# A change to a kernel

A Trainium2 kernel in Tile. Each change is traced through the code before it is run; then its result is given, and at the end why.

## The inputs

From the reference program:

~~~python
D_MODEL = 1024
BATCH = 1
SEQ = 128
DEPTH = 2
DEC_BATCH = 1
DEC_SEQ = 512
PAST_LEN = 128
GRID_W = 64
N_EVEN = (DEPTH + 1) // 2
N_ODD = DEPTH // 2
EPS = 1e-6
ROPE_BASE = 10000.0
Q_BLOCK = 128
F32 = jnp.float32
MLA_HEADS = 8
MLA_NOPE = 64
MLA_ROPE = 32
MLA_QK = MLA_NOPE + MLA_ROPE
MLA_V = 64
Q_LORA = 384
KV_LORA = 256
GDN_HEADS = 8
GDN_DK = 64
GDN_DV = 64
GDN_CONV = 3
GDN_CHUNK = 64
MLSTM_HEADS = 8
MLSTM_DK = 64
MLSTM_DV = 128
MLSTM_CHUNK = 64
D_FF = -(-8 * D_MODEL // (3 * 256)) * 256
EVEN_SIZES = (Q_LORA, KV_LORA, MLA_ROPE, GDN_HEADS * GDN_DK, GDN_HEADS * GDN_DK,
              GDN_HEADS * GDN_DV, GDN_HEADS * GDN_DV, 2 * GDN_HEADS, 2 * GDN_HEADS)
EVEN_IN = sum(EVEN_SIZES)
EVEN_MIX = MLA_HEADS * MLA_V + GDN_HEADS * GDN_DV
GDN_CONV_CH = GDN_HEADS * (2 * GDN_DK + GDN_DV)
ODD_SIZES = (MLSTM_HEADS * MLSTM_DK, MLSTM_HEADS * MLSTM_DK, MLSTM_HEADS * MLSTM_DV,
             MLSTM_HEADS * MLSTM_DV, 4 * MLSTM_HEADS)
~~~

The reference program's inputs, by name, type and shape:

~~~text
x_prompt: float32 [1, 128, 1024]
x_sample: float32 [1, 512, 1024]
c: float32 [1, 1024]
c_ctx: float32 [1024]
cache_mla_ckv: float32 [1, 1, 128, 256]
cache_mla_krope: float32 [1, 1, 128, 32]
state_gdn: float32 [1, 1, 2, 8, 64, 64]
state_mlstm_C: float32 [1, 1, 2, 8, 64, 128]
state_mlstm_n: float32 [1, 1, 2, 8, 64]
state_mlstm_m: float32 [1, 1, 2, 8]
norm_mix: float32 [2, 1024]
norm_ffn: float32 [2, 1024]
w_ada: float32 [2, 1024, 6144]
b_ada: float32 [2, 6144]
w_ffn_in: float32 [2, 1024, 5632]
w_ffn_out: float32 [2, 2816, 1024]
w_even_in: float32 [1, 1024, 2752]
w_even_out: float32 [1, 1024, 1024]
mla_q_a_norm: float32 [1, 384]
mla_kv_a_norm: float32 [1, 256]
w_mla_uq: float32 [1, 384, 768]
w_mla_ukv: float32 [1, 256, 1024]
mla_q_norm: float32 [1, 96]
mla_k_norm: float32 [1, 96]
gdn_conv: float32 [1, 3, 1536]
gdn_a_log: float32 [1, 2, 8]
gdn_dt_bias: float32 [1, 2, 8]
gdn_out_norm: float32 [1, 64]
w_odd_in: float32 [1, 1024, 3104]
w_odd_out: float32 [1, 1024, 1024]
mlstm_gate_bias: float32 [1, 4, 8]
mlstm_out_norm: float32 [1, 1024]
~~~

## The kernel

This version passes the check below. Parts that the changes do not touch are left out, as marked.

~~~python
from contextlib import ExitStack, nullcontext
import numpy as np
import concourse.bass as bass
import concourse.tile as tile
from concourse import mybir
F32 = mybir.dt.float32
F32R = mybir.dt.float32r
AF = mybir.ActivationFunctionType
ALU = mybir.AluOpType
AX = mybir.AxisListType
PSUM = bass.MemoryType.PSUM
DRAM = bass.MemoryType.DRAM
P = 128
# ... lines 14 to 27 left out
POOLED = [("even", u) for u in (18, 19, 20, 21)]
GRB = 3
WA = 2
FFG = [4, 4, 3]
# ... lines 32 to 38 left out
def _consts():
# ... lines 40 to 46 left out
    inv = (1.0 / (np.float32(10000.0) ** (np.arange(0, 16, 2, dtype=np.float32) / np.float32(16)))).astype(np.float32)
    ar = rows.astype(np.float32)[:, None] * inv
    ac = cols.astype(np.float32)[:, None] * inv
    ang = np.concatenate([ar, ar, ac, ac], axis=-1)
    cos = np.ones((P, 6, 32), np.float32)
    sin = np.zeros((P, 6, 32), np.float32)
    cos[:, 1:5] = np.cos(ang).reshape(4, P, 32).transpose(1, 0, 2)
    sn = np.sin(ang).reshape(4, P, 2, 2, 8).copy()
    sn[:, :, :, 0] *= -1
    sin[:, 1:5] = sn.reshape(4, P, 32).transpose(1, 0, 2)
    groups = {
        "consts": [
            ("ident", np.eye(P)),
            ("ones", np.ones((P, P))),
            ("mhalf", np.full((P, 40), -0.5)),
        ],
        "conste": [
            ("mf", same & (s <= t)),
            ("mb", same & (s >= t)),
            ("ms", same),
            ("ch0", (s < 64) & (t >= 0)),
            ("ch1", (s >= 64) & (t >= 0)),
            ("m64f", p64 <= t64),
            ("m64b", p64 >= t64),
            ("ml64", t64 < p64),
# ... lines 72 to 77 stand in the diff
            ("sin", sin.reshape(P, -1)),
        ],
        "consto": [
            ("uf", s <= t),
            ("ub", s >= t),
            ("bigf", np.where(s <= t, 0.0, BIG)),
            ("bigb", np.where(s >= t, 0.0, BIG)),
# ... lines 85 to 87 left out
    for gn, parts in groups.items():
# ... lines 89 to 92 left out
        r[gn] = np.concatenate([a.astype(np.float32) for _, a in parts], axis=1)
    return r
SLOT = np.array([0, 2, 4, 6, 1, 3, 5, 7])
def _fm(v):
    v = np.asarray(v)
    return v.reshape(-1, P).T
def _bc(v):
    v = np.asarray(v).reshape(1, -1)
    return np.broadcast_to(v, (P, v.shape[1]))
def _prep(inp):
    g = {k: np.asarray(v) for k, v in inp.items()}
# ... lines 104 to 110 stand in the diff
    cond[:, :, 0] = _fm(g["c"][0])
    cond[:, :, 1] = _fm(g["c_ctx"])
    d["cond"] = cond
    d["w_ada"] = g["w_ada"].reshape(2, KD, P, 6144)
    dup = lambda v: np.concatenate([v, v])
    wq96 = np.ones((P, 2), f)
    wq96[:64, 0] = g["mla_q_norm"][0][:64]
    wq96[:64, 1] = g["mla_k_norm"][0][:64]
    conv = g["gdn_conv"][0].T.reshape(12, P, 3).transpose(1, 0, 2).reshape(P, 36)
    parts = [
        ("nmix", np.concatenate([_fm(g["norm_mix"][l]) for l in range(2)], 1)),
        ("nffn", np.concatenate([_fm(g["norm_ffn"][l]) for l in range(2)], 1)),
        ("bada", np.concatenate([_fm(g["b_ada"][l]) for l in range(2)], 1)),
# ... lines 124 to 140 left out
    d["params"] = np.concatenate(parts and [a for _, a in parts], axis=1)
    def units(w):
        K, N = w.shape
        return w.reshape(K // P, P, N // P, P).transpose(2, 1, 0, 3)
    we = g["w_even_in"][0]
    cq, ckv, kr, gq, gk, gv, gz, ga, gb = np.split(we, np.cumsum([384, 256, 32, 512, 512, 512, 512, 16])[:], axis=1)
    sl = lambda a: a.reshape(DM, 2, 8)[:, :, SLOT].reshape(DM, 16)
    small = np.concatenate([kr, sl(ga), sl(gb), np.zeros((DM, 64), f)], axis=1)
    d["w_even"] = units(np.concatenate([small, cq, ckv, gk, gq, gv, gz], axis=1))
    d["w_eout"] = units(g["w_even_out"][0])
    d["w_uq"] = g["w_mla_uq"][0].reshape(3, P, 768)
    ukv = g["w_mla_ukv"][0].reshape(256, 8, 2, 64).transpose(0, 2, 1, 3).reshape(2, P, 1024)
    d["w_ukv"] = ukv
    wo = g["w_odd_in"][0]
    q, k, v, o, gates = np.split(wo, np.cumsum([512, 512, 1024, 1024]), axis=1)
    gates = np.concatenate([gates, np.zeros((DM, 96), f)], axis=1)
    d["w_odd"] = units(np.concatenate([gates, q, k, v, o], axis=1))
    d["w_oout"] = units(g["w_odd_out"][0])
    for l in range(2):
        wi = g["w_ffn_in"][l]
        gu = units(wi)
        d[f"w_fi{l}"] = np.stack([gu[:NF], gu[NF:]], axis=1)
        d[f"w_fo{l}"] = units(g["w_ffn_out"][l])
    d["cckv"] = g["cache_mla_ckv"][0, 0].T.reshape(2, P, P).transpose(1, 0, 2)
    d["ckr"] = g["cache_mla_krope"][0, 0]
    sg = g["state_gdn"][0, 0].reshape(2, 4, 2, 64, 64).transpose(2, 3, 0, 1, 4).reshape(P, 2, 4, 64)
    d["s0"] = sg
    C = np.concatenate([g["state_mlstm_C"][0, 0], g["state_mlstm_n"][0, 0][..., None]], axis=-1)
    d["c0"] = C.reshape(2, 4, 2, 64, 129).transpose(2, 3, 0, 1, 4).reshape(P, 2, 4, 129)
# ... lines 170 to 178 left out
def _finish(r):
    y = r["yT"].reshape(P, KD, T).transpose(1, 0, 2).reshape(DM, T)
    ys = np.ascontiguousarray(y[:, :TS].T)[None]
    yp = np.ascontiguousarray(y[:, TS:].T)[None]
    ckv = np.ascontiguousarray(r["nckv"].transpose(1, 0, 2).reshape(256, P).T)[None, None]
    kr = np.ascontiguousarray(r["nkr"])[None, None]
    un = lambda a: np.ascontiguousarray(a.reshape(2, 64, 2, 4, -1).transpose(2, 3, 0, 1, 4).reshape(1, 1, 2, 8, 64, -1))
    gd = un(r["ngdn"])
    C = un(r["nC"])
    return (yp, ys, ckv, kr, gd, np.ascontiguousarray(C[..., :128]), np.ascontiguousarray(C[..., 128]),
            np.ascontiguousarray(r["nm"].reshape(1, 1, 2, 8)))
class K:
    def __init__(s, nc, tc, I, O, es, dbg=None):
        s.nc, s.tc, s.I, s.O, s.es = nc, tc, I, O, es
        s.dbg = dbg or {}
        s.n = 0
        s.flip, s.sp, s.turn, s.gate, s.raws = False, None, 0, None, 0
        s.base = s.pool("base", 1)
        s.w = s.pool("w", 1)
        s.pa = s.pool("pa", 1, space=PSUM).tile([P, 512], F32, name="pa")
        s.pe = es.enter_context(ExitStack())
        s.banks(3)
        s.plan, s.parts, s.gen = [], [], None
        s.dr = s.pool("dr", 1, space=DRAM)
        s.groups = {}
        s.load_consts("consts", s.base)
        pr = s.params = s.base.tile([P, I["params"].shape[1]], F32, name="params")
        nc.sync.dma_start(pr, I["params"])
    def pool(s, name, bufs, es=None, **kw):
        if s.flip and "space" not in kw:
            kw["side"] = "left" if kw.get("side") == "right" else "right"
        if "space" not in kw or kw["space"] == PSUM:
            kw.setdefault("reuse_waits", "tile")
        return (es or s.es).enter_context(s.tc.tile_pool(name=name, bufs=bufs, **kw))
    def load_consts(s, gn, pool):
        t = s.groups[gn] = pool.tile(list(s.I[gn].shape), F32, name=gn)
        s.nc.sync.dma_start(t, s.I[gn])
    def c(s, n):
        gn, o, w = CONST_COLS[n]
        return s.groups[gn][:, o:o + w]
# ... lines 219 to 228 left out
    def mm(s):
        assert s.singles == 3
        return s.ps.tile([P, 2, 512], F32, name=s.nm("mm"), tag="mm", bufs=2)
    def p1(s):
        return s.ps.tile([P, 512], F32, name=s.nm("p1"), tag="p1", bufs=s.singles)
    def bank(s):
        s.turn = (s.turn + 1) % 5
        return (s.mm()[:, 0] if s.turn % 2 else s.p1())[:, :320]
    def t(s, pool, shape, tag, bufs, dt=F32):
        return pool.tile(shape, dt, name=s.nm(tag), tag=tag, bufs=bufs)
# ... lines 239 to 243 left out
    def cut(s, raw, hi, lo, eng=None):
        s.nc.scalar.copy(hi, raw)
        (eng or s.nc.vector).tensor_tensor(lo, raw, hi.bitcast(F32), op=ALU.subtract)
    def plain(s, key, src, shape):
        raw = s.t(s.w, shape, "wr", WR)
        s.nc.sync.dma_start(raw, src)
        yield 2
# ... lines 251 to 293 left out
    def wload(s, key, upto=None):
        s.feed(upto)
        _, k, hi, lo = s.parts.pop(0)
# ... lines 297 to 303 left out
    def chained(s, key, op, nk, P1, P5, U2, P2, U3, P3, P4):
        A, C, B = s.bank(), s.bank(), s.bank()
        for b, o, onto, read in (("B11", A, False, P1), ("T1", C, False, P5), ("T2", A, True, U2), ("B21", B, False, P2),
                                 ("T3", A, True, U3), ("B22", C, True, P3), ("T4", A, True, P4)):
# ... lines 308 to 331 left out
    def together(s, keys, op, nk, evac, between):
        with s.tc.issue_after(s.sqs[0].ins), s.tc.issue_after(s.sqs[1].ins):
            ws = [s.wload(k, len(keys) - i) for i, k in enumerate(keys)]
        for n in range(2):
# ... lines 336 to 340 left out
            if n == 0:
                last = s.last
# ... lines 343 to 359 left out
            nc.tensor.matmul(ps[:, j:j + 1], acc[:, j * P:(j + 1) * P], s.c("ones")[:, 0:1], start=True, stop=True)
# ... lines 361 to 371 left out
        nc.tensor.matmul(rb[:, 0, :512], s.c("ones"), dg[:, 0:4, :], start=True, stop=True)
        nc.tensor.matmul(rb[:, 1, :128], s.c("ones"), dg[:, 4, :], start=True, stop=True)
        return rb
    def norm_mod(s, xs, sw, sh, hi, lo, pool, own=False):
# ... lines 376 to 386 left out
    def split(s, full, hi, lo, eng=None):
        a = s.nc.scalar.copy(hi, full)
        b = (eng or s.nc.vector).tensor_tensor(lo, full, hi.bitcast(F32), op=ALU.subtract)
        s.last = a, b
# ... lines 391 to 417 left out
        for _ in range(n):
# ... lines 419 to 464 left out
    def tail(s, keys, op, nk, X, gate, norm=None):
# ... lines 466 to 487 left out
    def ffn(s, l, X, norm, ef, nxt=None):
        nc = s.nc
        n2 = lambda a: a.rearrange("p (n c) -> p n c", n=2)
        with ExitStack() as es:
# ... lines 492 to 495 left out
            tmp = lambda tag: s.t(late[0], [P, 320], tag, 1)
# ... lines 497 to 565 left out
def ffn_order():
# ... lines 567 to 571 left out
    for i, n in enumerate(FFG):
        last = i == len(FFG) - 1
        f0 = f
        for _ in range(n):
# ... lines 576 to 586 left out
class Norm:
    def __init__(s, k, X, sw, sh, pool, work, name):
        s.k, s.X, s.sw, s.sh, s.work = k, X, sw, sh, work
        s.b = k.pool(name, 1, work, side="right")
        s.acc, s.rb = {}, {}
        s.init(pool)
# ... lines 593 to 610 left out
            nc.tensor.matmul(ps[:, j:j + 1], s.acc[n][:, a:a + P], k.c("ones")[:, 0:1], start=True, stop=True)
# ... lines 612 to 623 left out
        nc.tensor.matmul(rb[:, :320], k.c("ones"), dg, start=True, stop=True)
# ... lines 625 to 632 left out
    def put(s, n):
# ... lines 634 to 643 left out
        s.k.last = u, v
class NormF(Norm):
# ... lines 646 to 654 left out
    def put(s, n):
# ... lines 656 to 680 left out
        def tmp():
# ... lines 682 to 708 left out
def body(nc, tc, I, O, dbg=None):
# ... lines 710 to 714 left out
        X, norm, e0 = even_mixer(s)
# ... lines 716 to 719 left out
        X, norm, e1 = odd_mixer(s, X, norm, x1, xw)
# ... lines 721 to 725 left out
def even_mixer(s):
    nc, I, O = s.nc, s.I, s.O
# ... lines 728 to 734 left out
    with ExitStack() as es:
# ... lines 736 to 745 left out
        Bg = [s.t(Bp, [P, 32, 64], f"B{i}", 1) for i in range(3)]
# ... lines 747 to 751 left out
        with ExitStack() as en:
# ... lines 753 to 776 left out
            def modulated(k0, k1):
                nc.vector.scalar_tensor_tensor(swm[:, k0:k1], in0=s.vec(0, 1)[:, k0:k1], scalar=1.0,
                                               in1=s.p("nmix")[:, k0:k1].unsqueeze(2).to_broadcast([P, k1 - k0, 2]), op0=ALU.add, op1=ALU.mult)
                for k in range(k0, k1):
                    eng = nc.gpsimd if k % 2 else nc.vector
                    for i, (a, b) in enumerate(((0, TS), (TS, T))):
                        eng.tensor_scalar(xs[k][:, a:b], xs[k][:, a:b], swm[:, k, i:i + 1], shm[:, k, i:i + 1], op0=ALU.mult, op1=ALU.add)
                    last = s.split(xs[k], hi[:, k, :], lo[:, k, :])
# ... lines 785 to 809 left out
        vp = s.pool("evx", 1, ev)
# ... lines 811 to 817 left out
        def put(kind, t, d, src):
# ... lines 819 to 824 left out
        with ExitStack() as ec:
# ... lines 826 to 877 left out
            def kqv_col(u):
# ... lines 879 to 886 left out
                nc.scalar.copy(pad[:, 514:642], ps[1][:, 192:320])
                cw = s.p("conv")
                y = s.t(cp, [P, 641], "y", 2)
                nc.scalar.mul(y, pad[:, 0:641], cw[:, ch * 3:ch * 3 + 1])
# ... lines 891 to 894 left out
                nc.scalar.activation(th, y, AF.Tanh, scale=0.5)
# ... lines 896 to 905 left out
                def post():
# ... lines 907 to 919 left out
                    for d in range(2):
                        nc.vector.tensor_tensor(o[:, 0:4, d], pt[0].rearrange("p (t a e) -> p t a e", t=4, a=2),
                                                fac[:, d, 0:4].unsqueeze(3).to_broadcast([P, 4, 2, 64]), op=ALU.mult)
                    nc.vector.tensor_tensor(o[:, 4], pt[1][:, :P].rearrange("p (a e) -> p a e", a=2).unsqueeze(1).to_broadcast([P, 2, 2, 64]),
                                            fac[:, :, 4].unsqueeze(3).to_broadcast([P, 2, 2, 64]), op=ALU.mult)
# ... lines 925 to 927 left out
            e8 = [P, 8, 64]
            sl = lambda x: x.rearrange("p (a b) t -> p a b t", a=2)
            def chunk(t, d_):
                kq = [s.p1(), s.p1()]
                for b in range(4):
                    for a in range(2):
                        for hf in range(2):
                            tok = slice(t * P + 64 * hf, t * P + 64 * hf + 64)
# ... lines 936 to 938 left out
                for d in range(2):
                    mk = c("m64f" if d == 0 else "m64b")
                    D = s.t(d_, e8, "D", GRB)
                    for hf in range(2):
                        nc.scalar.dma_start(D[64 * hf:64 * hf + 64], grd[hf, d * NT + t].unsqueeze(0).to_broadcast([64, 8, 64]))
                    nc.vector.tensor_tensor(D, D, gc[:, d, t, :].unsqueeze(2).to_broadcast(e8), op=ALU.subtract)
                    E1 = s.t(d_, e8, "E1", 2)
                    nc.scalar.activation(E1, D, AF.Relu, scale=-1.0)
                    nc.scalar.activation(E1, E1, AF.Exp, scale=-1.0)
                    if d == 0:
                        nc.scalar.activation(D, D, AF.Relu)
                        nc.scalar.activation(D, D, AF.Exp, scale=-1.0)
                        E2 = D
                    else:
                        E2 = E1
                    mb = s.t(d_, e8, "mb", 2)
                    nc.gpsimd.tensor_tensor(mb, b2[:, d, t, :].unsqueeze(2).to_broadcast(e8), c("ml64").unsqueeze(1).to_broadcast(e8), op=ALU.mult)
                    nc.vector.tensor_tensor(mb, mb, E2, op=ALU.mult)
                    em = s.t(d_, e8, "em", 2)
                    nc.gpsimd.tensor_tensor(em, E1, mk.unsqueeze(1).to_broadcast(e8), op=ALU.mult)
                    i0 = d * 16 + t % 2 * 8 if t < 4 else d * 8
                    bd = Bg[t // 2][:, i0:i0 + 8, :]
# ... lines 961 to 963 left out
                    put(0, t, d, em.rearrange("p s t -> p (s t)"))
# ... lines 965 to 968 left out
            def k_done():
# ... lines 970 to 972 left out
                nc.vector.tensor_tensor(b2, bt, rk2.unsqueeze(1).to_broadcast(sh4), op=ALU.mult)
# ... lines 974 to 982 left out
            def latent(u, x):
                ps = col(u)
                nc.scalar.copy(x.rearrange("p (n c) -> p n c", n=2), ps[:, :, :320])
            def normed(xs, rb, wn):
                for k, x in enumerate(xs):
                    for i, (a, b) in enumerate(((0, TS), (TS, T))):
                        nc.vector.scalar_tensor_tensor(x[:, a:b], in0=x[:, a:b], scalar=s.p(wn)[:, k:k + 1],
                                                       in1=rb[:, i, :b - a], op0=ALU.mult, op1=ALU.mult)
            def gz_col(u):
# ... lines 992 to 994 left out
                nc.scalar.activation(ov, ps[:, :, :320], AF.Tanh, scale=0.5)
# ... lines 996 to 1003 left out
            with ExitStack() as ek:
                kx["p"] = s.pool("ek", 1, ek, side="right")
# ... lines 1006 to 1017 left out
            with ExitStack() as e1:
                d_ = s.pool("ed1", 1, e1, side="right")
# ... lines 1020 to 1024 left out
                chunk(1, d_)
                latent(3, xq[2])
                chunk(2, d_)
                latent(4, xk[0])
                rq_ = s.rms(xq, 384, cp, ltags)
                chunk(3, d_)
                latent(5, xk[1])
# ... lines 1032 to 1037 stand in the diff
            post()
            post, nxt = nxt, kqv_col(10)
            post()
            post, nxt = nxt, kqv_col(11)
            post()
            gz_col(0)
            nxt()
            for u in range(1, 4):
                last = gz_col(u)
                if u == 1:
                    rk_ = s.rms(xk, 256, cp, ltags)
            rb = s.rb(rk_, cp, ("th", 1))
            with s.tc.issue_after(last.ins):
                normed(xk, rb, "kan")
# ... lines 1052 to 1067 stand in the diff
                r = slice(64 * hf, 64 * hf + 64)
                nc.vector.tensor_copy(SM[r, hf:8:2].rearrange("p t k s -> p k t s"), K3[r, :, 0, 0:4])
                nc.vector.tensor_copy(SM[r, 1 - hf:8:2][:, ::-1].rearrange("p t k s -> p k t s"), K3[r, :, 1, 0:4])
                nc.vector.tensor_copy(SM[r, 8 + hf], K3[r, :, 0, 4])
                nc.vector.tensor_copy(SM[r, 9 - hf], K3[r, :, 1, 4])
        s.wa = s.w, [P, 1024], "wr", WR
        eh.close()
        US = [Bg[i // 4][:, (i % 4) * 8:(i % 4) * 8 + 8, :].rearrange("p s d -> p (s d)") for i in range(10)]
        At = xx[:, :, :512]
        et = ExitStack()
        vt = s.t(s.pool("evt", 1, et, side="right"), [P, 6, 512], "vt", 1)
        zt = {4: US[8], 1: US[2], 2: US[3], 0: US[0], 3: US[1]}
        def delta(ts):
            on = {}
            for t in ts:
                o, sq = s.t(fp, [P, 512], "o", 2), s.t(fp, [P, 512], "on", 2)
                for hf in range(2):
                    r = slice(64 * hf, 64 * hf + 64)
# ... lines 1086 to 1090 left out
            yield 1
            for t in ts:
# ... lines 1093 to 1095 left out
                nc.vector.tensor_reduce(out=red, in_=sq.rearrange("p (s d) -> p s d", s=8), axis=AX.X, op=ALU.add)
# ... lines 1097 to 1101 left out
                nc.vector.tensor_tensor(sq.rearrange("p (b a d) -> p a b d", a=2, b=4), o.rearrange("p (a b d) -> p a b d", a=2, b=4),
                                        fac.rearrange("p (a b) -> p a b", a=2).unsqueeze(3).to_broadcast([P, 2, 4, 64]), op=ALU.mult)
                yield 1
            for t in ts:
# ... lines 1106 to 1109 left out
                yield 1
        def chain(pool):
            for n, _ in enumerate(scan(s, pool, qk, SM, EGL, scr, US)):
                yield 1
                if n in (7, 15):
                    yield from delta((4,) if n == 7 else (1, 2))
            yield from delta((0, 3))
        with ExitStack() as em:
            rows = [mla_rows(s, s.pool("mq", 1, et, side="right"))]
            ap = s.pool("ma", 1, em, side="right")
            room = xx.rearrange("p k t -> p (k t)")[:, :2560].rearrange("p (n h k) -> p n h k", n=5, h=4)
# ... lines 1121 to 1127 stand in the diff
            nc.vector.tensor_tensor(f2, rq, rq, op=ALU.mult)
            won = s.t(fp, [P, 1], "won", 1)
            nc.vector.tensor_scalar_mul(won, s.p("gon"), 0.5)
            ex = es.enter_context(ExitStack())
            steps = chain(s.pool("ef", 1, ex))
            s.banks(7)
            run(expand, steps, 1, 1, s.ada_more)
        hp = s.pool("mh", 1, et, side="right")
        rows.append(mla_rows(s, hp))
        heads = mla_heads(s, hp, rows, qTd, kTd, vt, At)
        run(heads, steps, 1, 1, s.ada_more)
        for _ in steps:
            pass
# ... lines 1141 to 1147 left out
        s.xp = s.pool("x", 1, s.es, side="right")
        X = s.t(s.xp, [P, KD, T], "x", 1)
        nc.sync.dma_start(X, I["xT"])
        ox = ExitStack()
        op = s.pool("eop", 1, ox, side="right")
# ... lines 1153 to 1157 left out
        for t in (4, 1, 2, 0, 3):
            r = slice(t * P, t * P + P)
# ... lines 1160 to 1163 left out
        norm = NormF(s, X, s.scale_w(0, 4, s.p("nffn")[:, 0:8]), s.vec(0, 3), s.pool("f0", 1, e0, side="right"), ExitStack(), "fw0")
# ... lines 1165 to 1167 left out
def run(a, b, na, nb, also=None, first=lambda: nullcontext()):
    while True:
        for _ in range(na or 1):
            if next(a, None) is None:
                return
            if also:
                also()
        for _ in range(nb):
            with first():
                next(b, None)
def softplus(s, pool, x, shape):
# ... lines 1179 to 1184 left out
    nc.scalar.activation(z, z, AF.Exp)
    nc.vector.tensor_scalar_add(w, z, 2.0)
    nc.vector.reciprocal(w, w)
    nc.vector.tensor_mul(w, w, z)
    nc.vector.tensor_mul(u, w, w)
    nc.vector.tensor_scalar_mul(q, u, 1.0 / 15)
    for d in (13, 11, 9, 7, 5, 3):
        nc.vector.scalar_tensor_tensor(q, in0=q, scalar=1.0 / d, in1=u, op0=ALU.add, op1=ALU.mult)
    nc.vector.scalar_tensor_tensor(q, in0=q, scalar=1.0, in1=w, op0=ALU.add, op1=ALU.mult)
    nc.vector.tensor_scalar(z, fl, 0.0, None, op0=ALU.max)
# ... lines 1195 to 1235 stand in the diff
        for n in range(ni):
            for hf in range(2):
                r2 = slice(64 * hf + 32, 64 * hf + 64)
                nc.tensor.matmul(Zv[64 * hf:64 * hf + 32, n, :], Bg[g][r2, n, 0:32], DT[r2, n, :], start=True, stop=True)
        yield 1
        for hf in range(2):
            r1 = slice(64 * hf, 64 * hf + 32)
            nc.scalar.mul(X[r1, :ni], Zv[r1, :ni], -1.0)
        Fp = k.mm()
        Fv = Fp.rearrange("p a (n c) -> p (a n) c", c=32)
        for n0, n1, d in ranges:
            for n in range(n0, n1):
                for hf in range(2):
                    r1 = slice(64 * hf, 64 * hf + 32)
                    if d == 0:
                        nc.tensor.matmul(Fv[64 * hf:64 * hf + 32, n, :], DN[r1, n, :], X[r1, n, :], start=True, stop=True)
                    else:
                        nc.tensor.matmul(Fv[64 * hf + 32:64 * hf + 64, n, :], X[r1, n, :], DN[r1, n, :], start=True, stop=True)
            src = DT if d == 0 else DN
            for q in range(2):
# ... lines 1256 to 1258 left out
                else:
                    nc.scalar.mul(x, src[:, n0:n1, :], h)
            for hf in range(2):
                if d == 0:
                    r = slice(64 * hf, 64 * hf + 32)
                    nc.scalar.copy(TT[r, n0:n1, 32:64], Fv[r, n0:n1, :])
                else:
                    r = slice(64 * hf + 32, 64 * hf + 64)
                    nc.scalar.copy(TT[r, n0:n1, 0:32], Fv[r, n0:n1, :])
        for i in range(ni // 8):
            t, d = (2 * g + i % 2, i // 2) if g < 2 else (4, i)
            s.put(3, t, d, TT[:, i * 8:i * 8 + 8, :].rearrange("p s i -> p (s i)"))
        yield 1
def scan(s, pool, qk, SM, EGL, scr, US):
    nc = s.nc
    S = {}
    e8 = [P, 8, 64]
# ... lines 1276 to 1278 left out
    for st in order:
# ... lines 1280 to 1285 left out
        if st == 0:
            S[0] = s.t(pool, [P, 2, 4, 64], "S0", 2)
            nc.sync.dma_start(S[0], s.I["s0"])
# ... lines 1289 to 1292 left out
        last = st == 7
# ... lines 1294 to 1296 left out
        if not last:
            Sn = s.t(pool, [P, 2, 4, 64], f"S{seq}", 2)
            if not zero:
                for d, t, hf in dirs:
                    nc.gpsimd.tensor_tensor(Sn[:, d], St[:, d], EGL[:, hf, d, t, :].unsqueeze(2).to_broadcast([P, 4, 64]), op=ALU.mult)
        for g in range(2):
            B = (2 * g, 2 * g + 1)
            gj = J[:, 1, :].rearrange("p (b a d) -> p a b d", a=2, b=4)[:, :, 2 * g:2 * g + 2, :]
            gv = lambda x: x.rearrange("p (a b d) -> p a b d", a=2, b=4)[:, :, 2 * g:2 * g + 2, :]
            f = lambda k: SM[:, st, k, :].rearrange("p (a b) -> p a b", a=2)[:, :, 2 * g:2 * g + 2].unsqueeze(3).to_broadcast([P, 2, 2, 64])
            A = [s.p1(), s.p1()]
            kqv = [x[:, :256].rearrange("p (i b d) -> p i b d", i=2, b=2) for x in A]
            vp = [x[:, 256:].rearrange("p (a b d) -> p a b d", a=2, b=2) for x in A]
            if not zero:
                for i in (1, 0):
                    for b in B:
                        for a in range(2):
                            for d, t, hf in dirs:
                                tok = slice(t * P + 64 * hf, t * P + 64 * hf + 64)
# ... lines 1316 to 1319 left out
                nc.vector.tensor_tensor(gv(r), gj, gv(r), op=ALU.subtract)
# ... lines 1321 to 1326 left out
            slots = [(a, b - 2 * g, (a * 4 + b) * 64) for a in range(2) for b in B]
            for a, b, c0 in slots:
                for d, t, hf in dirs:
                    rows = slice(64 * hf, 64 * hf + 64)
                    nc.tensor.matmul(vp[hf][rows, a, b], J[rows, 3, c0:c0 + 64], rr[rows, c0:c0 + 64], start=True, stop=True)
            for hf in range(2):
                rows = slice(64 * hf, 64 * hf + 64)
                nc.vector.tensor_tensor(gv(vn)[rows], vp[hf][rows], f(1)[rows], op=ALU.mult)
            if not last:
                for b in B:
                    for a in range(2):
                        for d, t, hf in dirs:
                            rows = slice(64 * hf, 64 * hf + 64)
# ... lines 1340 to 1342 left out
                for d, _, hf in dirs:
                    so = Sn[:, d, 2 * g:2 * g + 2, :]
                    sv = kqv[hf][:, 1]
                    if zero:
                        nc.vector.tensor_copy(so, sv)
                    else:
                        nc.vector.tensor_tensor(so, sv, so, op=ALU.add)
            for a, b, c0 in slots:
                for d, t, hf in dirs:
                    rows = slice(64 * hf, 64 * hf + 64)
                    nc.tensor.matmul(vp[hf][rows, a, b], J[rows, 0, c0:c0 + 64], vn[rows, c0:c0 + 64], start=True, stop=True)
            for hf in range(2):
                rows = slice(64 * hf, 64 * hf + 64)
                if zero:
                    nc.vector.tensor_copy(gv(US[st])[rows], vp[hf][rows])
                else:
                    nc.vector.tensor_tensor(gv(US[st])[rows], vp[hf][rows], gv(US[st])[rows], op=ALU.add)
            yield 1
        if not last:
            S[seq] = Sn
    nc.sync.dma_start(s.O["ngdn"], S[1])
def mla_expand(s, ap, xq, xk, tabs, sm, qTd, kTd, vt, room, rows, context):
    nc, I, O, c = s.nc, s.I, s.O, s.c
    later, sts = [], []
    def parts(xs, extra):
# ... lines 1368 to 1370 left out
        for k in range(nk):
            last = s.split(xs[k], hi[:, k, extra:], lo[:, k, extra:], s.nc.gpsimd if nk == 2 and k == 1 else None)
        return hi, lo, last
    def tokmm(hi, lo, t, ws, nk, n):
        ps = [s.p1(), s.p1()]
        for k in range(nk):
            for i, (a, j) in enumerate(((hi, 0), (lo, 0), (hi, 1))):
                for h in range(2):
                    mm = nc.tensor.matmul(ps[h][:, :n], a[:, k, t * P:(t + 1) * P], ws[k][j][:, h * n:h * n + n],
# ... lines 1380 to 1403 left out
    hi, lo, last = parts(xq, 0)
    ws = [s.wload(("uq", k)) for k in range(3)]
    cw, sw = tabs["qnr"]
    for i, t in enumerate((4, 0, 1, 2, 3)):
# ... lines 1408 to 1418 left out
        nc.vector.tensor_tensor(qt, qt, r.unsqueeze(2).to_broadcast([P, 8, 96]), op=ALU.mult)
# ... lines 1420 to 1428 left out
        if i == 2:
# ... lines 1430 to 1446 left out
            cc = s.t(ap, [P, 2, P], "cc", 1)
            nc.sync.dma_start(cc, I["cckv"])
        yield 1
    hi, lo, _ = parts(xk, P)
# ... lines 1451 to 1479 left out
def mla_context(s, pool, room, qTd, kTd, vt, At):
    nc, c = s.nc, s.c
    scale = 96.0 ** -0.5
# ... lines 1483 to 1494 left out
        nc.vector.tensor_tensor(p_, s3, mx.unsqueeze(2).to_broadcast(e4), op=ALU.subtract)
        nc.scalar.activation(p_, p_, AF.Exp, scale=scale)
# ... lines 1497 to 1513 left out
def mla_heads(s, hp, rows, qTd, kTd, vt, At):
    nc, c = s.nc, s.c
    scale = 96.0 ** -0.5
    for b in range(4):
# ... lines 1518 to 1522 left out
        for t in range(4):
# ... lines 1524 to 1531 left out
            for a in range(2):
# ... lines 1533 to 1544 left out
                nc.scalar.copy(pT[:, 4, :], u[:, a, :])
                nc.scalar.copy(pT[:, 0:4, :], sa.rearrange("p (j q) -> p j q", j=4))
                pTs.append(pT)
                if a == 0:
                    yield 1
# ... lines 1550 to 1553 left out
            nc.gpsimd.tensor_copy(rb, rs.unsqueeze(2).to_broadcast([P, 2, 64]))
# ... lines 1555 to 1557 left out
            nc.scalar.copy(At[:, t, b * P:(b + 1) * P], u[:, 2, :])
            nc.tensor.matmul(u[:, 3, :], rb.rearrange("p a d -> p (a d)"), c("ident"), start=True, stop=True)
            nc.vector.tensor_tensor(At[:, t, b * P:(b + 1) * P], At[:, t, b * P:(b + 1) * P], u[:, 3, :], op=ALU.mult)
            yield 1
def odd_mixer(s, X, norm, x1, xw):
    nc, I, O, c = s.nc, s.I, s.O, s.c
# ... lines 1564 to 1570 left out
    e8 = [P, 8, P]
    with ExitStack() as es:
        ev = es.enter_context(ExitStack())
        vp = s.pool("ov", 1, ev)
        vt = s.t(vp, [P, NT, 8, 129], "ovt", 1)
        qF = [s.t(vp, [P, T], f"qF{b}", 1) for b in range(4)]
        kF = [s.t(vp, [P, T], "kF", 4) for b in range(4)]
        xs = {}
        def col(u):
            return s.lin(("odd", u), norm.op, KD)
        with ExitStack() as ec:
            cp = s.pool("oc", 1, ec)
# ... lines 1583 to 1585 left out
            def evac(i, n, ps):
                r = slice(n * 320, n * 320 + 320)
                if i == 0:
                    nc.scalar.copy(gT[:, r], ps[:32])
                else:
                    d, sc = qk_dst(i)
                    nc.scalar.mul(d[:, r], ps, sc)
            s.together([("odd", u) for u in range(3)], norm.op, KD, evac, lambda: norm.put(1))
            xw.close()
            bp = s.pool("ob", 1, x1, side="right")
# ... lines 1596 to 1606 left out
            cc = s.t(cp, sh4, "cc", 1)
# ... lines 1608 to 1613 left out
            def gates0():
# ... lines 1615 to 1617 left out
                nc.vector.tensor_tensor(gt, pt[:, :160].rearrange("p (t k) -> p t k", t=NT),
                                        s.p("gbias").unsqueeze(1).to_broadcast([P, NT, 32]), op=ALU.add)
# ... lines 1620 to 1624 left out
            def gates1():
# ... lines 1626 to 1629 left out
                nc.tensor.matmul(pb[:, 80:160], c("ones"), fl(lf), start=True, stop=True)
                nc.vector.tensor_copy(fl(b), pb[:, :80])
                nc.vector.tensor_copy(fl(tot), pb[:, 80:160])
                nc.vector.tensor_tensor(cc, v4(gt[:, :, 0:16]), b, op=ALU.subtract)
            def gates2():
                pr = s.p1()
                for d in range(2):
                    nc.tensor.transpose(pr[:40, d * P:(d + 1) * P], f3(cc[:, d]), c("ident"))
# ... lines 1638 to 1643 left out
            def gates3():
# ... lines 1645 to 1667 left out
                nc.vector.tensor_tensor(ea, mp, M, op=ALU.subtract)
                nc.scalar.activation(ea, ea, AF.Exp)
            def gates4():
                pw = s.p1()
                for i, src in enumerate((cm[:, 0], cm[:, 1], ea[:, 0], ea[:, 1])):
# ... lines 1673 to 1676 left out
                for t in (4, 0, 3, 1, 2):
                    for d in range(2):
                        nc.sync.dma_start(W[t][d], rows[t * 8:t * 8 + 8, d, :].unsqueeze(0).to_broadcast(e8))
                nc.vector.tensor_tensor(en, b, cm, op=ALU.add)
                nc.scalar.activation(en, en, AF.Exp, scale=-1.0)
                nc.vector.tensor_tensor(ws, cc, ml, op=ALU.subtract)
                nc.scalar.activation(ws, ws, AF.Exp)
                dec = s.t(cp, sh4, "dec", 1)
                nc.vector.tensor_tensor(dec, mp, ml, op=ALU.subtract)
                nc.scalar.activation(dec, dec, AF.Exp)
                dv = dec.rearrange("p d t (b a) -> p (d t) a b", a=2)
                for a in range(2):
                    nc.vector.tensor_copy(decS.rearrange("p d t b -> p (d t) b")[64 * a:64 * a + 64], dv[64 * a:64 * a + 64, :, a, :])
# ... lines 1690 to 1698 stand in the diff
                for b_ in range(4):
                    for a in range(2):
                        r = slice(64 * a, 64 * a + 64)
                        nc.tensor.matmul(kq[a][:, b_ * P:(b_ + 1) * P], kF[b_][r, tok], qF[b_][r, tok], start=True, stop=True)
                for d in range(2):
                    wv = W[t][d].rearrange("p (b a) t -> p a b t", a=2)
                    for a in range(2):
# ... lines 1706 to 1709 left out
                nc.scalar.copy(kt[:, t], pt.rearrange("p (h e) -> p h e", h=8))
            todo = [gates0, gates1, gates2, gates3, gates4, lambda: weights(4)]
            for u in range(3, 9):
                ps = col(u)
                d, sc = qk_dst(u)
                nc.scalar.mul(n2(d), ps[:, :, :320], sc)
# ... lines 1716 to 1720 left out
            for d in range(2):
                nc.sync.dma_start(Cb[d][0], I["c0"][:, d])
            def v_post(h, vF):
                for ts, pt in (((0, 1, 2, 3), s.p1()), ((4,), s.pa)):
                    for i, t in enumerate(ts):
                        nc.tensor.transpose(pt[:, i * P:(i + 1) * P], vF[:, t * P:(t + 1) * P], c("ident"))
                    n = len(ts)
                    nc.scalar.copy(vt[:, ts[0]:ts[0] + n, h, 0:128], pt[:, :n * P].rearrange("p (t d) -> p t d", t=n))
            todo = [(0, 4), (3, 0), (1, 3), (2, 1), (None, 2)]
            prev = None
            for h in range(8):
                ps = col(9 + h)
                vF = s.t(cp, [P, T], "vF", 2)
                nc.scalar.copy(n2(vF), ps[:, :, :320])
# ... lines 1735 to 1744 left out
        rp = s.pool("or", 1, er, side="right")
        cur = {}
        seen = set()
        def load_ab(d, t):
            ab = s.t(vp, [P, 4, P], "kF", 4)
            for a in range(2):
                nc.sync.dma_start(ab[64 * a:64 * a + 64],
                                  rows[t * 8:t * 8 + 8, 2 + d, :].rearrange("(b a) x -> a b x", a=2)[a].unsqueeze(0).to_broadcast([64, 4, P]))
            return ab
        def prep(d, t, zero, last):
            qa = None
            if not zero:
                ab = load_ab(d, t)
                qa = s.t(vp, [P, 4, P], "kF", 4)
# ... lines 1759 to 1761 left out
            if not last:
                kw = s.t(rp, [P, 8, 64], "kw", 2)
                nc.vector.tensor_tensor(kw, kt[:, t], ws[:, d, t, :].unsqueeze(2).to_broadcast([P, 8, 64]), op=ALU.mult)
            return qa, kw
        def step(d, t, zero, last, qa, kw):
            pn = [s.p1() for _ in range(3)] + [s.pa]
            Cd = None if zero else Cb[d][cur.get(d, 0)]
            bank = lambda a, b_: pn[2 * a + b_ // 2][:, (b_ % 2) * 129:(b_ % 2) * 129 + 129]
            for b_ in range(4):
                for a in range(2):
                    nc.tensor.matmul(bank(a, b_), W[t][d][:, 2 * b_ + a, :], vt[:, t, 2 * b_ + a, :], start=True, stop=zero)
                for a in range(2):
                    if not zero:
                        r = slice(64 * a, 64 * a + 64)
                        nc.tensor.matmul(bank(a, b_), qa[r, b_, :], Cd[r, b_, :], start=False, stop=True)
            if not last:
                pc = s.mm()
# ... lines 1779 to 1782 left out
                if zero:
                    Cn = s.t(rp, [P, T], "og", 7)[:, :516].rearrange("p (b v) -> p b v", b=4)
                    nc.scalar.copy(Cn.rearrange("p (n b) v -> p n b v", n=2), pcv)
# ... lines 1786 to 1801 left out
            for j in range(4):
                nc.vector.tensor_tensor(ho[:, j // 2, j % 2], pv[j][:, :, :128],
                                        db[:, j // 2, 2 * (j % 2):2 * (j % 2) + 2].unsqueeze(2).to_broadcast([P, 2, P]), op=ALU.mult)
        def final(t):
# ... lines 1806 to 1809 left out
            nc.vector.tensor_reduce(out=red, in_=sq, axis=AX.X, op=ALU.add)
# ... lines 1811 to 1813 left out
            nc.vector.tensor_tensor(h_, h_, fac.unsqueeze(2).to_broadcast(e8), op=ALU.mult)
            def post():
                for hf in range(2):
# ... lines 1817 to 1819 left out
                    nc.scalar.copy(sq[:, 4 * hf:4 * hf + 4, :], ps.rearrange("p (h t) -> p h t", h=4))
# ... lines 1821 to 1825 left out
        def gate_col(h):
            ps = col(17 + h)
            o = z[h] = s.t(rp, [P, T], "og", 7)
            nc.scalar.activation(n2(o), ps[:, :, :320], AF.Tanh, scale=0.5)
# ... lines 1830 to 1833 left out
        for i, ts in enumerate(order):
            zero, last = i == 0, i == 4
            nx = []
            for d in range(2):
                step(d, ts[d], zero, last, *pr[d])
                if not last:
# ... lines 1840 to 1847 left out
        X = s.t(s.xp, [P, KD, T], "x", 1)
# ... lines 1849 to 1875 left out
def kernel(**inputs):
# ... lines 1877 to 1880 left out
    I = {k: nc.dram_tensor(f"in_{k}", v.shape, mybir.dt.from_np(v.dtype), kind="ExternalInput").ap() for k, v in d.items()}
    O = {k: nc.dram_tensor(f"out_{k}", list(sh), F32, kind="ExternalOutput").ap() for k, sh in _OUTS}
# ... lines 1883 to 1886 left out
~~~

## The check

Each version is built for the chip and then run in the instruction-level simulator with its race detector on. The run must end, and the outputs must be finite and agree with the reference within bounds. A version can fail by a data race, a semaphore race, a deadlock, NaN or inf, wrong values, a read of memory that it has not written, or a refusal by the build. The simulator fills memory that was never written with NaN and refuses most reads of bytes that still belong to an earlier tile. Tile gives a tile its slot at its first write; tiles of one tag take their slots in the order in which the code first writes them, while other ready work may be reordered; a deadlock over slots is found when the kernel is built. The race detector takes semaphore waits and drains, with what follows from them, as order. Queue order serves between TensorE's matmuls and transposes, except in the row-tile case below; on another engine it does not order a compute instruction's write after an earlier compute instruction's read, whatever the distance. It also counts as data races, when nothing orders them, two engines on one PSUM bank and 32-partition quadrant, reads included; two matmuls from different row tiles of one tiling mode into one bank and quadrant; and two Pool instructions in which different Q7 cores both read or both write the same 16 partitions, the cores being counted from each operand's start partition. A wait on an engine's compute instruction covers its earlier compute instructions. Most reads of SBUF or PSUM bytes last written under another tensor's name are refused, padding included.

## Change 1, to the kernel above

~~~diff
--- before.py
+++ after.py
@@ -72,6 +72,7 @@
             ("sel", (p[:, None] // 64) == np.arange(2)[None, :]),
             ("half", np.full((P, 40), 0.5)),
             ("half32", (p[:, None] // 32) % 2 == np.arange(2)[None, :]),
+            ("half16", (p[:, None] // 16) % 2 == 1),
         ],
         "rot": [
             ("cos", cos.reshape(P, -1)),
@@ -104,7 +105,8 @@
     f = np.float32
     d = {}
     d.update(_consts())
-    d["low32"] = np.broadcast_to(np.tril(np.ones((32, 32), f)).reshape(1, 1024), (P, 1024))
+    d["low16"] = np.concatenate([np.broadcast_to(np.tril(np.ones((16, 16), f)).reshape(1, 256), (P, 256)),
+                                 np.tile(np.eye(32, dtype=f), (4, 1))], axis=1)
     x = np.concatenate([g["x_sample"][0], g["x_prompt"][0]], axis=0)
     d["xT"] = x.T.reshape(KD, P, T).transpose(1, 0, 2)
     cond = np.zeros((P, KD, 32), f)
@@ -1032,6 +1034,7 @@
                 normed(xq, s.rb(rq_, cp, ("th", 1)), "qan")
                 chunk(4, d_)
             kv = ExitStack()
+            dp = s.pool("esd", 1, ec, side="right")
             kx["p"] = s.pool("ekv", 1, kv, side="right")
             nxt = kqv_col(8)
             post, nxt = nxt, kqv_col(9)
@@ -1052,16 +1055,14 @@
             for k in range(2):
                 nc.sync.dma_start(O["nckv"][:, k, :], xk[k][:, TS:])
             kv.close()
-            sv = Solve(s, vp, Bg, put)
+            sv = Solve(s, vp, Bg, put, dp)
             with ExitStack() as e2:
                 zp = s.pool("ez0", 1, e2, side="right")
-                sv.eliminate(0, zp)
-                last = sv.eliminate(2, zp)
-                for _ in sv.joined(0, zp):
-                    pass
-                sv.eliminate(1, zp)
-                for _ in sv.joined(2, zp):
-                    pass
+                for g in range(3):
+                    last = sv.eliminate(g)
+                for g in range(2):
+                    for _ in sv.joined(g, zp):
+                        pass
             with s.tc.issue_after(last.ins):
                 nc.gpsimd.tensor_tensor(rq, nqk[:, 0], v3("mhalf"), op=ALU.pow)
             for hf in range(2):
@@ -1121,7 +1122,7 @@
             expand = mla_expand(s, ap, xq, xk, tabs, sm, qTd, kTd, vt, room[:96, 0:2].rearrange("p n h k -> p (n h) k"), rows[0],
                                 lambda: mla_context(s, ap, room[:, 2:], qTd, kTd, vt, At))
             with ExitStack() as ez:
-                run(sv.joined(1, s.pool("ez", 1, ez)), expand, 1, 1)
+                run(sv.joined(2, s.pool("ez", 1, ez)), expand, 1, 1)
             ev.close()
             fp = s.pool("eo", 1, es)
             f2 = s.t(fp, [P, NT, 8], "f2", 1)
@@ -1195,41 +1196,68 @@
     nc.vector.scalar_tensor_tensor(z, in0=q, scalar=2.0, in1=z, op0=ALU.mult, op1=ALU.add)
     return z.rearrange("p (d t s) -> p d t s", d=shape[1], t=shape[2]) if len(shape) == 4 else z
 class Solve:
-    def __init__(s, k, pool, Bg, put):
-        s.k, s.Bg, s.put = k, Bg, put
-        X = k.t(pool, [P, 2, 32, 32], "X", 1)
-        s.X = [X[:, 0], X[:, 1], k.t(pool, [P, 32, 32], "X2", 1)]
-        s.tmp = k.t(pool, [P, 3, 256], "tmp", 1)
-    def eliminate(s, g, pool):
-        nc, x, B = s.k.nc, s.X[g], s.Bg[g]
-        eng = nc.gpsimd if g == 2 else nc.vector
-        D = s.k.t(pool, [P, 32, 32], "DT", 1)
-        nc.scalar.copy(D, B[:, :, 0:32])
-        for q in (1, 3):
-            r = slice(32 * q, 32 * q + 32)
-            nc.scalar.copy(D[r], B[r, :, 32:64])
+    def __init__(s, k, pool, Bg, put, dpool):
+        s.k, s.dpool, s.Bg, s.put = k, dpool, Bg, put
+        s.X = k.t(pool, [P, 3, 1056], "X", 1)
+        s.tmp = k.t(pool, [P, 3, 128], "tmp", 1)
+        low = Bg[2][:, 16:32, :].rearrange("p n c -> p (n c)")[:, :288]
+        k.nc.sync.dma_start(low, k.I["low16"])
+        s.low, s.one = low[:, :256].rearrange("p (i c) -> p i c", i=16), low[:, 256:]
+    def x(s, g):
+        return s.X[:, g, :1024].rearrange("p (i c) -> p i c", i=32)
+    def eliminate(s, g):
+        k, nc, B, x = s.k, s.k.nc, s.Bg[g], s.x(g)
+        ni = 16 if g == 2 else 32
+        odd = [slice(32, 64), slice(96, 128)]
+        even = [slice(0, 32), slice(64, 96)]
+        D = k.t(s.dpool, [P, 32, 32], "Dg", 1)
+        nc.scalar.copy(D[:, :ni], B[:, :ni, 0:32])
+        for r in odd:
+            nc.scalar.copy(D[r, :ni], B[r, :ni, 32:64])
         nc.vector.transpose(out=x, in_=D.rearrange("p n j -> p j n"))
-        nc.gpsimd.memset(x.rearrange("p i c -> p (i c)")[:, 0:1024:33], 1.0)
-        if g == 2:
-            low = B[:, 16:, :].rearrange("p n c -> p (n c)")
-            nc.sync.dma_start(low, s.k.I["low32"])
-            s.low = low.rearrange("p (i c) -> p i c", i=32)
-        for j in range(31):
-            n, m = 31 - j, j + 1
-            sh = [P, n, m]
-            tv = s.tmp[:, g, :n * m].rearrange("p (i c) -> p i c", i=n)
-            eng.tensor_tensor(tv, x[:, j, j + 1:].unsqueeze(2).to_broadcast(sh), x[:, j, :m].unsqueeze(1).to_broadcast(sh), op=ALU.mult)
-            i = eng.tensor_tensor(x[:, j + 1:, :m], x[:, j + 1:, :m], tv, op=ALU.subtract)
-        return i
+        nc.gpsimd.memset(s.X[:, g, 0:1024:33], 1.0)
+        nc.gpsimd.memset(x[:, 0:16, 16:32], 0.0)
+        h = k.c("half16")
+        for r in even:
+            nc.scalar.mul(B[r, :ni, 0:16], B[r, :ni, 0:16], h[r])
+            nc.gpsimd.memset(B[r, :ni, 16:32], 0.0)
+        nc.scalar.mul(B[:, :ni, 32:48], B[:, :ni, 32:48], h)
+        nc.gpsimd.memset(B[:, :ni, 48:64], 0.0)
+        bl = s.X[:, g].rearrange("p (b r) -> p b r", b=2)[:, :, 0:512].rearrange("p b (i c) -> p b i c", c=32)
+        for j in range(15):
+            n, m = 15 - j, j + 1
+            sh = [P, 2, n, m]
+            tv = s.tmp[:, g, :2 * n * m].rearrange("p (b i c) -> p b i c", b=2, i=n)
+            nc.vector.tensor_tensor(tv, bl[:, :, j, j + 1:16].unsqueeze(3).to_broadcast(sh), bl[:, :, j, :m].unsqueeze(2).to_broadcast(sh), op=ALU.mult)
+            nc.vector.tensor_tensor(bl[:, :, j + 1:16, :m], bl[:, :, j + 1:16, :m], tv, op=ALU.subtract)
+        return nc.vector.tensor_tensor(bl[:, :, :, 0:16], bl[:, :, :, 0:16], s.low.unsqueeze(1).to_broadcast([P, 2, 16, 16]), op=ALU.mult)
     def joined(s, g, pool, bufs=1):
-        k, nc, Bg, X = s.k, s.k.nc, s.Bg, s.X[g]
-        (nc.gpsimd if g == 2 else nc.vector).tensor_tensor(X, X, s.low, op=ALU.mult)
+        k, nc, Bg, X = s.k, s.k.nc, s.Bg, s.x(g)
         TT = k.t(pool, [P, 32, 64], "TT", bufs)
         DT = k.t(pool, [P, 32, 32], "DT", 1)
         DN = k.t(pool, [P, 32, 32], "DN", 1)
         nc.vector.transpose(out=DT.rearrange("p n i -> p i n"), in_=X)
         nc.vector.transpose(out=DN.rearrange("p n c -> p c n"), in_=X.rearrange("p i c -> p c i"))
         ni = 16 if g == 2 else 32
+        qs = [slice(32 * q, 32 * q + 32) for q in range(4)]
+        mm = lambda: k.mm().rearrange("p a (n c) -> p (a n) c", c=32)
+        Zv = mm()
+        for n in range(ni):
+            for q, r in enumerate(qs):
+                nc.tensor.matmul(Zv[r, n, :], Bg[g][r, n, 32 * (q % 2):32 * (q % 2) + 32], DT[r, n, :], start=True, stop=True)
+        yield 1
+        nc.vector.scalar_tensor_tensor(X[:, :ni], in0=Zv[:, :ni], scalar=-1.0, in1=s.one.unsqueeze(1).to_broadcast([P, ni, 32]),
+                                       op0=ALU.mult, op1=ALU.add)
+        Tv, Nv = mm(), mm()
+        for n in range(ni):
+            for r in qs:
+                nc.tensor.matmul(Tv[r, n, :], DN[r, n, :], X[r, n, :], start=True, stop=True)
+        for n in range(ni):
+            for r in qs:
+                nc.tensor.matmul(Nv[r, n, :], X[r, n, :], DN[r, n, :], start=True, stop=True)
+        nc.scalar.copy(DT[:, :ni], Tv[:, :ni])
+        nc.scalar.copy(DN[:, :ni], Nv[:, :ni])
+        yield 1
         ranges = [(0, ni // 2, 0), (ni // 2, ni, 1)]
         Zp = k.mm()
         Zv = Zp.rearrange("p a (n c) -> p (a n) c", c=32)
@@ -1690,9 +1718,9 @@
             def weights(t):
                 for d in range(2):
                     e = W[t][d]
-                    nc.gpsimd.tensor_tensor(e, e, c("bigf" if d == 0 else "bigb").unsqueeze(1).to_broadcast(e8), op=ALU.add)
-                    nc.vector.tensor_tensor(e, cc[:, d, t, :].unsqueeze(2).to_broadcast(e8), e, op=ALU.subtract)
-                    nc.scalar.activation(e, e, AF.Exp)
+                    nc.vector.tensor_tensor(e, e, c("bigf" if d == 0 else "bigb").unsqueeze(1).to_broadcast(e8), op=ALU.add)
+                    for h in range(8):
+                        nc.scalar.activation(e[:, h, :], e[:, h, :], AF.Exp, bias=cc[:, d, t, h:h + 1], scale=-1.0)
             def scores(t):
                 tok = slice(t * P, t * P + P)
                 kq = [s.p1(), s.p1()]
~~~

### Trace

1. The diff, hunk by hunk.
- `_consts`: adds the one-column constant `half16`, 1 on partitions 16-31 of each 32.
- `_prep`: `low32` becomes `low16`, [128, 288]: a 16x16 lower triangle, then a tiled 32x32 identity.
- New pool `dp` ("esd", `side="right"` in the call), opened on `ec` inside the span of `kv`.
- Call order: `eliminate` 0, 1, 2, then `joined` 0 and 1; `joined(2)` moves into `run`.
- `Solve`: `X` is one [128, 3, 1056] tile; `low` and `one` live in `Bg[2][:, 16:32]`; tag "Dg", bufs 1; elimination runs on two 16x16 blocks; `Bg` is masked.
- `joined`: three more "mm" PSUM tiles (`Zv`, `Tv`, `Nv`), with matmuls on four quadrants.
- `weights`: the add moves to VectorE; the subtract folds into eight Exp activations with a bias.

2. Is the pool order legal? `kv = ExitStack()` creates nothing, then `dp` opens on `ec`, then "ekv" opens on `kv`. "ekv" sits above `dp` and closes at `kv.close()`. "ez0" opens and closes above `dp`. `dp` is used only in `eliminate`, inside `ec`. It adds 4096 bytes per partition while "ekv" is open. `X` grows from 12288 to 12672 bytes and `tmp` shrinks from 3072 to 1536. The SBUF total cannot be formed from the printed lines.

3. Is unwritten memory read for g = 2? The old code copied `B[:, :, 0:32]` into all 32 rows of `D`. The new code has `ni = 16 if g == 2 else 32` and writes only `D[:, :ni]` and `D[r, :ni]`. The next line is `nc.vector.transpose(out=x, in_=D.rearrange("p n j -> p j n"))`, with no slice.
- g = 0: the first "Dg" tile is written for n 0..31, all 4096 bytes per partition, and read whole.
- g = 1: the second "Dg" tile takes the same single slot and is also written whole.
- g = 2: the third "Dg" tile takes that slot again. Only n 0..15 are written, bytes 0..2047 of each partition. The transpose reads n 0..31, bytes 0..4095.

Bytes 2048..4095 were last written under the g = 1 tile's name, since `t` names each tile with `s.nm(tag)`. No memset or copy of `D[:, 16:]` appears in `eliminate`, and the function is printed whole in the diff. The simulator refuses most reads of bytes that belong to an earlier tile, this one among them. This read occurs on every schedule.

4. Does the `low` DMA conflict with `Bg[2]`? In `chunk`, t = 4 gives `i0 = d * 8`, so it writes rows 0..15 of `Bg[2]`. The DMA writes flat elements 0..287 of rows 16 onward, that is rows 16..20. For g = 2, every mask line in `eliminate` is limited to `:ni`, rows 0..15. The ranges are disjoint, and the readers of `s.low` and `s.one` depend on the DMA through the tile.

5. Are the block indices in range? `bl` splits 1056 into two halves of 528. Block 1 starts at 528 = 16*32 + 16, which is x[16, 16]. Its view ends at 528 + 511 = 1039, below 1056. The columns used are below 16, so the last element touched is 528 + 15*32 + 15 = 1023. The padding 1024..1055 is never read.
- j = 0: n = 15, m = 1, 30 elements of `tmp`.
- j = 7: n = 8, m = 8, 128 elements, exactly the row size.
- j = 14: n = 1, m = 15, 30 elements.

Each `tv` is written before it is read. `0:1024:33` sets the 32 diagonal entries. `x[:, 0:16, 16:32]` is zeroed. The block `x[:, 16:32, 0:16]` is not cleared. It holds B at rows 0..15, columns 16..31 of the 32-block, where `ml64` (`t64 < p64`) is zero. The product lines 961 to 963 are left out.

6. Are the masks on `Bg` right? On even quadrants, columns 0:16 are kept on rows 16..31 and columns 16:32 are zeroed, leaving the off-diagonal 16x16 block. On odd quadrants, columns 32:48 get the same treatment and 48:64 are zeroed. Odd quadrants keep columns 0:32, which the later join reads as `Bg[g][r2, n, 0:32]`. `h[r]` starts at the same partition as `B[r]`. The Pool memsets on `B[r, ...]` have only one operand. The memset at partitions 0..31 and the one at 64..95 both use cores counted from their own start, on different partitions. `B[:, :ni, 48:64]` covers partitions 64..79 with core 4, where the earlier memset used core 0. The check counts that as a race unless a wait orders them, and these write disjoint columns. The waits Tile places there are not visible in the source. This stays a possible data race, and it could arise at g = 0.

7. Do the new matmuls collide in PSUM? `Zv[r, n, :]` puts n 0..15 in bank 0 and n 16..31 in bank 1. For each q, the operands and the output all start at partition 32q. The Trainium skill page "PSUM — Partial Sum Buffer" states that unordered writes from different row tiles of one tiling mode collide in one bank and quadrant. Here, each row tile owns its quadrant within a tile. All have `start=True, stop=True`, so nothing accumulates. q = 3 uses tile (96, 96); the Trainium skill page "TensorE: Matmul & The Clock Gate" lists 0/32/64/96 as positions.

8. Do the "mm" slots deadlock? bufs is 2. `Zv` is released after the `scalar_tensor_tensor`, which has one PSUM input. `Tv` and `Nv` are then live together in two slots. `Nv` needs only `Zv`'s slot and `DN`, and the copy into `DN` follows the `Nv` matmuls. `Zp` follows the `DT` copy. For g = 2, `Zv` is held across `yield 1` while `expand` advances, and `joined(2)` runs before `s.banks(7)`. The printed lines of `tokmm` use `p1`; much of the rest of `mla_expand` is left out. No cycle shows in the printed lines.

9. `weights`: the activation computes exp(-e + cc), the old value. The bias `cc[:, d, t, h:h + 1]` is a [128, 1] fp32 SBUF operand, which is legal. The add has two SBUF inputs, both starting at partition 0. This code runs in the odd layer, well after step 3.

10. Ranking. The read in step 3 is certain: the third "Dg" tile is half written and read whole, over the second tile's bytes. It comes in `eliminate(2)`, before any `joined`. The Pool pairing of step 6 could come earlier but depends on unseen waits. A space refusal is possible but cannot be summed. The forecast is a refused read of another tile's data at the transpose for g = 2.

Verdict before the run: it reads memory that it has not written, or goes out of bounds (chance of passing: 6 in 100).

### Result

The version read memory that it had not written, or went out of bounds.

~~~text
RuntimeError: Attempt to read data for sbuf tensor Dg363_2655 (id: 306) accessed memory that's potentially conflicting with
  - Dg362_2611 (line 240, 
~~~

## Trying a fix

Step 3 found it. The refused read of Dg363_2655 is the g = 2 transpose, and Dg362_2611 is the g = 1 tile in the same slot; the message is cut after line 240. The transpose moves `n` onto partitions in 32x32 blocks, so rows 16..31 must be written instead of sliced away.

~~~diff
--- before.py
+++ after.py
@@ -1215,4 +1215,6 @@
         for r in odd:
             nc.scalar.copy(D[r, :ni], B[r, :ni, 32:64])
+        if ni < 32:
+            nc.scalar.mul(D[:, ni:], B[:, :ni, 0:32], 0.0)
         nc.vector.transpose(out=x, in_=D.rearrange("p n j -> p j n"))
         nc.gpsimd.memset(s.X[:, g, 0:1024:33], 1.0)
~~~

The scaled copy fills the remaining 16 x 32 = 512 elements per partition with zeros from finite rows of `Bg[2]`, behind the ScalarE copies that take the slot. The zeros reach only unused problems, and no space is added. The remaining risk is the one in step 6: the Pool memset from partition 64 and the full-height memsets give partitions 64..95 to different cores. Left-out waits decide it, so passing is only somewhat likelier than not. Chance of passing: 57 in 100.

The patched version passed the check.

The run confirms the zero fill and the `:ni` copies together; the patched version was not run on a chip. The patch removes the refused read, since the transpose now reads only bytes written under its own tile's name. By the printed lines the values that the program uses are the same with and without it, so it only quiets the check. It gives up nothing of the change and adds one ScalarE operation for g = 2. Three buffers for "Dg" would not do, as rows 16..31 would then be unwritten. Copying all 32 rows of `B` would bring in the constants of `low16`.

## Why change 1 failed

The rule comes from the check: most reads of bytes last written under another tensor's name are refused, whatever becomes of the values. The earlier kernel also transposed a whole `D`, but `nc.scalar.copy(D, B[:, :, 0:32])` had filled all 32 rows first.

By the printed code only the checker objects (chip not run). The transpose puts problem n on partition n of each 32, and elimination stays within a partition. The stale values are g = 1's data; they reach rows 16..31 of `DT` and `DN`, which the printed matmuls, copies and `s.put` of `joined` skip for n at or above `ni`. Three lines of `joined` are left out.

The trace in hindsight. Step 3 decided it, and its counts hold. One sentence is inexact: step 8 says that `Nv` needs only `Zv`'s slot and `DN`, but its matmuls also read `X`. The `scalar_tensor_tensor` that frees `Zv`'s slot also writes `X`, so the step's conclusion stands.

Step 6 left open a race between Pool memsets, resting on unseen waits. The patched version keeps those lines and the race detector accepts them, so that second fault is absent for the check. The pass also settles step 2's SBUF total and step 8's slot cycle, both build matters that rested on left-out lines. Step 5's uncleared block `x[:, 16:32, 0:16]` rested on the left-out product lines; the patched version's values agree with the reference. Step 3's use of `s.nm(tag)` rested on an unprinted body, and the two distinct names in the message confirm it.

To carry over. When a change narrows the writes of a tile to `:ni` for one loop trip, check every later reader of that tile for the same slice. An unsliced transpose of a half-written shared-slot tile reads the previous tile's bytes.
